# A change to a kernel

A Trainium2 kernel in raw Bass. Each change is traced through the code before it is run; then its result is given, and at the end why.

## The inputs

From the reference program:

~~~python
D_MODEL = 1024
BATCH = 1
SEQ = 512
DEPTH = 1
RET_HEADS = 8
RET_DK = 64
RET_DV = 128
RET_CHUNK = 128
DIFF_HEADS = 8
DIFF_DK = 64
DIFF_DV = 2 * DIFF_DK
Q_BLOCK = 128
EPS = 1e-6
RET_QK = RET_HEADS * RET_DK
RET_V = RET_HEADS * RET_DV
DIFF_QK = DIFF_HEADS * 2 * DIFF_DK
DIFF_V = DIFF_HEADS * DIFF_DV
IN_SPLITS = (RET_QK, RET_QK, RET_V, RET_V, DIFF_QK, DIFF_QK, DIFF_V, DIFF_V, D_MODEL, D_MODEL)
N_IN = 2 * RET_QK + 2 * RET_V + 2 * DIFF_QK + 2 * DIFF_V + 2 * D_MODEL
D_MIX = D_MODEL
A_HEAD_DIM = 64
A_HEADS = (D_MIX // 2) // A_HEAD_DIM
A_WIDTH = A_HEADS * A_HEAD_DIM
DILATED_PATTERNS = ((128, 1), (512, 4), (2048, 16))
BLOCK = 128
B_HEADS = 8
QK_NOPE_DIM = 64
QK_ROPE_DIM = 32
V_HEAD_DIM = (D_MIX - A_WIDTH) // B_HEADS
B_WIDTH = B_HEADS * V_HEAD_DIM
Q_LORA_RANK = 256
KV_LORA_RANK = 128
ROPE_THETA = 10000.0
REL_BUCKETS = 32
REL_MAX_DISTANCE = 2048
IN_COLS = sum(IN_SPLITS_2)
_drawn_inputs = setup_inputs
def setup_inputs(seed=0):
    out = dict(first_inputs(seed))
    for name, value in second_inputs(seed + 1).items():
        if name != "x":
            out[name + "_2"] = value
    return out
def setup_inputs(seed=0):
    import zlib
    import numpy as np
    out = dict(_drawn_inputs(seed))
    spreads = {}
    factors = {'norm_g': 3.206,
     'ret_norm_g': 8.0,
     'diff_q_norm_g': 8.0,
     'diff_k_norm_g': 8.0,
     'diff_lq1': 200.0,
     'diff_lk1': 53.648,
     'diff_lq2': 8.0,
     'diff_lk2': 8.0,
     'diff_sub_norm_g': 8.0,
     'rel_bias_2': 8.0,
     'norm_gain_2': 6.105,
     'a_q_gain_2': 8.0,
     'a_k_gain_2': 8.0,
     'q_c_gain_2': 8.0,
     'kv_c_gain_2': 8.0,
     'qn_gain_2': 8.0,
     'qr_gain_2': 8.0,
     'kn_gain_2': 8.0,
     'kr_gain_2': 8.0}
    for name, (base, spread) in spreads.items():
        noise = np.random.default_rng([zlib.crc32(name.encode()), seed]).standard_normal(out[name].shape)
        drawn = base * np.exp(spread * noise) if base else spread * noise
        out[name] = __import__('jax').numpy.asarray(drawn.astype(out[name].dtype))
    for name, factor in factors.items():
        out[name] = (out[name] * factor).astype(out[name].dtype)
    return out
~~~

## The kernel

This version passes the check below. Parts that the changes do not touch are left out, as marked.

~~~python
from contextlib import ExitStack
import math
import numpy as np
import concourse.bass as bass
from concourse import mybir
F32 = mybir.dt.float32
F32R = mybir.dt.float32r
I32 = mybir.dt.int32
ALU = mybir.AluOpType
ACT = mybir.ActivationFunctionType
AX = mybir.AxisListType
P = 128
S = 512
D = 1024
TT = S // P
KD = D // P
EPS = 1e-6
MASKED = -1.0e30
RH, RDK, RDV = 8, 64, 128
H, DK, DV = 8, 64, 128
N_IN = 9216
A_W = 512
QL, KVL, ROPE, NOPE = 256, 128, 32, 64
IN2 = 4 * A_W + QL + KVL + ROPE + A_W
LAM_INIT = 0.8 - 0.6
MLA_K = NOPE + ROPE
RAW_SLOTS, CHUNK = 2, 2
SPLIT_SLOTS = 4
NCOL = 44
TOP = 3.0e38
Z_CQ, Z_KCAT, Z_QLAT = 1536, 1536, 2304
RSQRT_MAGIC = 1597463007.0
ROUND_MAGIC = 1.5 * 2.0 ** 23
TWO_PI_PARTS = (6.28125, 0.00193023681640625, 5.0663948059082e-06, 9.8371e-10)
def plan():
    g = []
    g += [("w_in", 0, 512, KD, "queryT", 0)]
    g += [("w_in", 512 * i, 512, KD, "copy", 512 * i) for i in range(1, 4)]
    g += [("w_in", 7168 + 512 * i, 512, KD, "tanhT", 512 * i) for i in range(2)]
    g += [("w_in", 2048 + 512 * i, 512, KD, "gate", 512 * i) for i in range(2)]
    g += [("ret_w_o", 512 * i, 512, KD, "mixT", 512 * i) for i in range(2)]
    for what, pair in (("qk", 0), ("vg", 0), ("qk", 1), ("vg", 1), ("qk", 2), ("qk", 3), ("vg", 2), ("vg", 3)):
        c0, c1 = (3072, 4096) if what == "qk" else (5120, 6144)
        g += [("w_in", (c0 + 256 * pair, c1 + 256 * pair), 512, KD, what, pair)]
    g += [("w_in", 8192 + 512 * i, 512, KD, "tanhT", 512 * i) for i in range(2)]
    g += [("diff_w_o", 512 * i, 512, KD, "mixaddT", 512 * i) for i in range(2)]
    g += [("w_out", 512 * i, 512, KD, "residualT", 512 * i) for i in range(2)]
    g += [("w_in_2", 2048, 416, KD, "copy", Z_CQ)]
    g += [("w_in_2", 512 * i, 512, KD, "copy", 512 * i) for i in range(2)]
    g += [("w_uq_2", 384 * i, 384, QL // P, "copy", Z_QLAT + 384 * i) for i in range(2)]
    g += [("w_in_2", 1024, 512, KD, "copy", 1024)]
    g += [("w_ukv_2", 512 * i, 512, KVL // P, "copykv", 512 * i) for i in range(2)]
    g += [("w_in_2", 1536, 512, KD, "gateT", 0), ("w_in_2", 2464, 512, KD, "gateT", 512)]
    g += [("w_out_2", 512 * i, 512, KD, "residualT", 512 * i) for i in range(2)]
    return g
GROUPS = plan()
NG = len(GROUPS)
NK = [g[3] for g in GROUPS]
SLAB0 = [sum(NK[:i]) for i in range(NG)]
GROUP_OF = [g for g in range(NG) for _ in range(NK[g])]
# ... lines 61 to 68 stand in the diff
TANHS = [g for g in range(NG) if GROUPS[g][4] == "tanhT"]
G_RET_OUT, G_DIFF_OUT, G_OUT, G_LAYER2, G_UQ, G_UKV, G_OUT2 = 8, 20, 22, 24, 27, 30, 34
G_ROW, G_LAM, G_RET0, G_RET, G_LAT, G_CT, G_VALUES, G_GATES = 1, 2, 3, 4, 24, 26, 29, 32
G_QD, G_DIFF, G_DIFF0, G_DIFF1 = 10, 11, 11, 19
G_QK, G_VG = (10, 12, 14, 15), (11, 13, 16, 17)
HEAD_NORM = {10: 0, 12: 1, 14: 2, 15: 3, 25: 0, 26: 512}
TURNED = {G_RET_OUT: 8, G_DIFF_OUT: 16}
TURN0 = {g: KD * i for i, g in enumerate(TURNED)}
# ... lines 77 to 83 stand in the diff
            return max(0, n0 + (n1 - n0) * (v - v0 + 1) // (v1 - v0))
    return DIFF_STEPS[-1][1]
def turn_count(w, i):
    return 2 * w + 2 - i
HEAD_SUMS = {5: 0, 8: 1, 11: 2, 14: 3}
NORM_STEPS = range(15, 31, 2)
OUT_NORM_STEPS = range(10, 42, 4)
FIRST_TURN = TT * KD + 8
SQUARES_AT = {1: 0, 2: 1, 4: 2, 6: 3}
def keys_spread_at(w):
    v = next(v for v in range(300) if diff_due(v) >= 10 * (w - 1) + 4) if w else FIRST_TURN + TT
    return 2 * math.ceil((v / TT + 5.6) / 2)
KEYS_SPREAD = {keys_spread_at(w): w for w in range(H)}
RET_SLAB = SLAB0[G_RET0]
RET_STEPS = 4 * (RH // 2 + 1)
def ret_step_of(s):
    n = s - RET_SLAB
    return divmod(n, 4) if 0 <= n < RET_STEPS else (None, None)
def in_diff(g):
    return G_DIFF0 <= g <= G_DIFF1
HEAD_STEPS = 3 * (4 * H + 2) + 1
HEADS_FIRST = 23
def heads_slot_of(g, k):
    return TT * (SLAB0[g] + k - SLAB0[G_VALUES])
def heads_due(v):
    return max(0, min(HEAD_STEPS, v - HEADS_FIRST + 1))
def since_gates(g, k, t):
    e = heads_slot_of(g, k) + t
    for gg in (G_GATES, G_GATES + 1):
        end = heads_slot_of(gg, KD)
        if -TT <= e - end <= TT:
            return gg, e - end
    return None, None
def in_heads(g):
    return G_VALUES <= g <= G_OUT2
def in_steps(g):
    return in_diff(g) or in_heads(g)
def turn_at(n):
    p, c = divmod(n + 5, 4)
    if not 1 <= p < H:
        return None
    if p < H // 2:
        return (p, c - 2) if c >= 2 else None
    return p, c
def turn_number(p, c):
# ... lines 129 to 138 left out
NORMED_INPUT = [g[0] in ("w_in", "w_in_2") for g in GROUPS]
def shape_constants():
# ... lines 141 to 156 left out
    count = sum(((dd % r == 0) & (dd // r <= w // r)).astype(int) for w, r in ((128, 1), (512, 4), (2048, 16)))
# ... lines 158 to 169 left out
def build(nc, a):
    with ExitStack() as ctx:
        def sb(name, shape, dt, scope=ctx):
            return scope.enter_context(nc.sbuf_tensor(name, shape, dt))
        def sem(name):
            return ctx.enter_context(nc.semaphore(name))
# ... lines 176 to 186 left out
        with ExitStack() as scope:
            z_sb = sb("z_sb", [P, TT, 3072], F32, scope)
# ... lines 189 to 243 left out
        rms = sb("rms", [P, 2, 2, TT], F32)
# ... lines 245 to 248 left out
        squares_1 = [bias[:, i, :] for i in range(2)]
        angles = gateT[:, 2, :]
        k_sums = gateT[:, 3, 0:32]
        probs = sgd_sb[:, :, :].rearrange("p (n j) s -> p n j s", j=2)
        onehot = prob[0:32, 0, :, :].rearrange("p a b -> p (a b)")[:, 0:640]
        logc = prob[0:H, 1, :, :].rearrange("p a b -> p (a b)")[:, 0:640]
        bias_row = tmp[0:H, :, :].rearrange("p a b -> p (a b)")[:, 0:640]
        bias_dram = nc.dram_tensor("bias_dram", [H, 640], F32)
        rms_dram = nc.dram_tensor("rms_dram", [2, S], F32)
        Z = [ctx.enter_context(nc.psum_tensor(f"Z{i}", [P, 512], F32)) for i in range(4)]
        A = [ctx.enter_context(nc.psum_tensor(f"A{i}", [P, 512], F32)) for i in range(4)]
        kdec_c, qdec_c, chunk_c, freq_c = small[:, 0:8], small[:, 8:16], small[:, 16:20], small[:, 20:36]
        rms_ready, rms_out, rms_in_row = sem("rms_ready"), sem("rms_out"), sem("rms_in_row")
        mix_tanh, m_high, m_low = sem("mix_tanh"), sem("m_high"), sem("m_low")
        x2_high, x2_low, x2_square, x2_sum, x2_mm = (sem(n) for n in ("x2_high", "x2_low", "x2_square", "x2_sum", "x2_mm"))
        pair_out, pair_gated, pair_hi, pair_lo = sem("pair_out"), sem("pair_gated"), sem("pair_hi"), sem("pair_lo")
        h_turned, h_qk, h_mm, h_max, h_exp = sem("h_turned"), sem("h_qk"), sem("h_mm"), sem("h_max"), sem("h_exp")
        h_inv, h_pt, h_pt_out, h_o = sem("h_inv"), sem("h_pt"), sem("h_pt_out"), sem("h_o")
        row_spread, row_turned, row_evicted, pair_first = (sem(n) for n in ("row_spread", "row_turned", "row_evicted", "pair_first"))
        w_first, x_hi, x_lo = sem("w_first"), sem("x_hi"), sem("x_lo")
        x_loaded = [sem(f"x_loaded{t}") for t in range(TT)]
        xt_loaded = [sem(f"xt_loaded{i}") for i in range(5)]
        q_scaled = sem("q_scaled")
        g_loaded, c_loaded, d_loaded, warm = sem("g_loaded"), sem("c_loaded"), sem("d_loaded"), sem("warm")
        x_again, causal_in, row_out = sem("x_again"), sem("causal_in"), sem("row_out")
        dil_in = [sem(f"dil_in{i}") for i in range(4)]
        out_done = sem("out_done")
        raw_ready = [sem("raw_ready0"), sem("raw_ready1")]
        hi_ready, lo_ready, slab_used, z_ready = sem("hi_ready"), sem("lo_ready"), sem("slab_used"), sem("z_ready")
        z_by_act, z_by_dve, th_ready, th_used = sem("z_by_act"), sem("z_by_dve"), sem("th_ready"), sem("th_used")
        t_ready, t_hi, t_lo = sem("t_ready"), sem("t_hi"), sem("t_lo")
        sq_ready, sq_used, src_ready = sem("sq_ready"), sem("sq_used"), sem("src_ready")
        acc_ready = sem("acc_ready")
        cols_ready, lam_dots, lam_exps, lam_ready = sem("cols_ready"), sem("lam_dots"), sem("lam_exps"), sem("lam_ready")
        row_mm, row_ready, o_normed = sem("row_mm"), sem("row_ready"), sem("o_normed")
        gated, head_normed = sem("gated"), sem("head_normed")
        r_t, r_turned, r_s, r_u, r_i = (sem(n) for n in ("r_t", "r_turned", "r_s", "r_u", "r_i"))
        r_kf, r_pf, r_sf = sem("r_kf"), sem("r_pf"), sem("r_sf")
        r_xe, q_latent = sem("r_xe"), sem("q_latent")
        qk_t, qk_out, bias_r = sem("qk_t"), sem("qk_out"), sem("bias_r")
        q_hi, q_lo, k_hi, k_lo, k_in = sem("q_hi"), sem("q_lo"), sem("k_hi"), sem("k_lo"), sem("k_in")
        s_mm, s_max, s_exp, s_comb = sem("s_mm"), sem("s_max"), sem("s_exp"), sem("s_comb")
        s_inv, s_scaled = sem("s_inv"), sem("s_scaled")
        gd_tanh, o_squared = sem("gd_tanh"), sem("o_squared")
        p_t, p_out, o_mm, o_out = sem("p_t"), sem("p_out"), sem("o_mm"), sem("o_out")
        lat_square, lat_summed = sem("lat_square"), sem("lat_summed")
# ... lines 295 to 305 stand in the diff
            if s == SLAB0[g] + NK[g] - 1:
                eng.wait_ge(z_ready, 4 * (g + 1))
            else:
                eng.wait_ge(slab_used, s - g + 1)
        LAG = 2
        def tanh_of(g):
            return sgd_sb if g > G_DIFF else sg_sb
        def block_of(g, t):
            return GROUPS[g][5] // P + t
        def mixed(k):
            return (m_hi[:, k, :], m_lo[:, k, :]) if k < KD // 2 else (oT_hi[:, k - KD // 2, :], oT_lo[:, k - KD // 2, :])
        def normed(g, t):
            if g >= G_LAYER2:
                return z_sb[:, t, HEAD_NORM[g]:HEAD_NORM[g] + 512].rearrange("p (b c) -> p b c", b=2)
            c0 = 256 * HEAD_NORM[g]
            return z_sb[:, t, 0:2048].rearrange("p (b c) -> p b c", b=2)[:, :, c0:c0 + 256]
        def diff_qk_bank(w, i):
            return A[2] if w else A[2 + i]
        def stack_slot(w, j):
            return 2 * (w % 2) + j
        halves = (slice(0, DK), slice(DK, P))
        def diff_probs(j, n, w):
            return x_sb[:, n % 4, 512 * j:512 * j + w]
        LATENT_SQUARES = [("q", i) for i in range(2 * TT)] + [("k", t) for t in range(TT)]
        sin_k = lam_v[:, 0, :].rearrange("p (t f) -> p t f", t=TT)
        cos_k = lam_v[:, 1, :].rearrange("p (t f) -> p t f", t=TT)
        sin_q, cos_q = ([gateT[:, 2, 128 * j + 64 * i:128 * j + 64 * (i + 1)].rearrange("p (t f) -> p t f", t=TT)
                         for i in range(2)] for j in range(2))
        q4 = z_sb[:, :, Z_QLAT:Z_QLAT + 768].rearrange("p t (h e) -> p t h e", h=H)
        def turn_gain(g, k):
            return cols[:, TURNED[g] + k:TURNED[g] + k + 1]
        def diff_values(h):
            return z_sb[:, :, 2048 + 128 * h:2048 + 128 * h + 128]
        def head_source(p, c):
            if p < H // 2:
                return z_sb[:, :, 512 * c + P * p:512 * c + P * (p + 1)]
            c0 = (Z_KCAT if c % 2 else Z_QLAT) + MLA_K * (2 * (p - H // 2) + c // 2)
            return z_sb[:, :, c0:c0 + MLA_K]
        def head_rows(p, j):
            return slice(DK * j, DK * (j + 1)) if p < H // 2 else slice(0, MLA_K)
        def head_slot(p, j):
            return 2 * (p % 2) + (j if p >= H // 2 else 0)
        def head_values(p, j, kb):
            if p < H // 2:
                return z_sb[:, kb, 1024 + P * p + 64 * j:1024 + P * p + 64 * (j + 1)]
            c0 = P * (2 * (p - H // 2) + j) + NOPE
# ... lines 352 to 368 left out
        def o_raw(p):
            if p < 3:
                return gateT[:, 4 + p, :]
            return z_sb[:, p - 3, 0:512] if p < 7 else z_sb[:, 0, 512:1024]
# ... lines 373 to 376 left out
        def _(sp):
            def chunk(c):
                g, k, n = CHUNKS[c]
                name, col, width = GROUPS[g][0:3]
                if c >= RAW_SLOTS:
                    sp.wait_ge(lo_ready, CHUNK_START[c - RAW_SLOTS] + CHUNKS[c - RAW_SLOTS][2])
                if GROUPS[g][4] in ("qk", "vg"):
# ... lines 384 to 450 left out
                            shifted = bass.AP(tensor=v.tensor, offset=640 * (2 * p + j), ap=[[1, P], [1, S]])
                            slot = 2 * (p % 2) + j
                            sp.dma_start(head_bias(slot), shifted).then_inc(dil_in[slot], 16)
                chunk(c)
            for i in range(2):
                for t in range(TT):
                    sp.wait_ge(z_by_dve, dve_evacs[NG - 2 + i] + t + 1)
                    kb = block_of(NG - 2 + i, t)
                    sp.dma_start(a["out"][P * kb:P * (kb + 1), :], x2T[:, kb, :]).then_inc(out_done, 16)
            sp.wait_ge(out_done, 16 * 2 * TT)
        @block.scalar
        def _(act):
            count = {"t": 0, "th": 0, "acc": 0}
            def hi(s):
                g, c = GROUP_OF[s], CHUNK_OF[s]
                width = GROUPS[g][2]
                if s == 0:
                    act.wait_ge(w_first, 16)
                else:
                    act.wait_ge(raw_ready[c % RAW_SLOTS], RAW_DUE[c])
                if s >= SPLIT_SLOTS:
                    slab_freed(act, s - SPLIT_SLOTS)
                act.copy(w_hi[:, s % SPLIT_SLOTS, 0:width],
                         raw[:, c % RAW_SLOTS, s - CHUNK_START[c], 0:width]).then_inc(hi_ready, 1)
            def take(g, t):
                _, _, width, _, kind, arg = GROUPS[g]
                if kind != "gateT":
                    act.wait_ge(z_ready, 4 * g + t + 1)
                if kind == "queryT":
                    act.copy(qT[:, t, :], Z[t][:, :]).then_inc(z_by_act, 1)
                elif kind == "qk":
                    if g == G_RET_OUT + 2 and t == 0:
                        act.wait_ge(z_by_dve, dve_evacs[G_RET_OUT + 2])
                    act.activation(normed(g, t), Z[t][:, :].rearrange("p (b c) -> p b c", b=2), ACT.Copy,
                                   scale=rms[:, 0, 0, t:t + 1]).then_inc(z_by_act, 1)
                elif kind == "copy":
                    if g == G_LAT:
                        act.copy(z_sb[:, t, arg:arg + width], Z[t][:, 0:width]).then_inc(z_by_act, 1)
                    elif NORMED_INPUT[g]:
                        layer = int(g >= G_LAYER2)
                        act.wait_ge(rms_ready, layer + 1)
                        act.activation((z_ret if g < G_RET else z_sb)[:, t, arg:arg + width], Z[t][:, 0:width], ACT.Copy,
                                       scale=rms[:, layer, 0, t:t + 1]).then_inc(z_by_act, 1)
                    else:
                        act.copy(z_sb[:, t, arg:arg + width], Z[t][:, 0:width]).then_inc(z_by_act, 1)
# ... lines 496 to 503 stand in the diff
                        act.wait_ge(th_used, 8)
                    else:
                        act.wait_ge(z_by_dve, dve_evacs[G_VG[arg - 1]] + t + 3)
                    act.activation(tmp[:, t % 2, 0:256], Z[t][:, 256:512], ACT.Tanh,
                                   scale=rms[:, 0, 1, t:t + 1]).then_inc(gd_tanh, 1)
                elif kind in ("gate", "gateT"):
                    if kind == "gateT":
                        if count["th"] > 2 * TT:
                            act.wait_ge(th_used, count["th"] - 1)
                        act.wait_ge(z_by_dve, dve_evacs[g] + t + 1)
                        act.activation(tmp[:, t % 2, :], gateT[:, arg // P + t, :], ACT.Tanh,
                                       scale=0.5).then_inc(th_ready, 1)
                    else:
                        if count["th"] >= TT:
                            act.wait_ge(th_used, count["th"] - TT + 1)
                        act.activation(gate_th[:, t, :], Z[t][:, :], ACT.Tanh,
                                       scale=rms[:, 0, 1, t:t + 1]).then_inc(th_ready, 1)
                    count["th"] += 1
            def turned(dst, gain):
                act.wait_ge(t_ready, count["t"] + 1)
                act.activation(dst, A[count["t"] % 4][:, :], ACT.Copy, scale=gain).then_inc(t_hi, 1)
                count["t"] += 1
            def x_high(k):
                act.wait_ge(xt_loaded[XT_DMA[k]], 16)
                act.activation(hT_hi[:, k, :], xT[:, k, :], ACT.Copy, scale=cols_in[:, k:k + 1]).then_inc(x_hi, 1)
            def row_squares():
                for t in range(TT):
                    act.wait_ge(x_loaded[t], 16)
                    act.activation(o_sb[:, t, :], x_sb[:, t, :], ACT.Square,
                                   accum_out=acc[:, t:t + 1]).then_inc(acc_ready, 1)
            def rms_written(layer):
                act.wait_ge(rms_ready, layer + 1)
                act.dma_start(rms_dram[layer, :].rearrange("(t p) -> p t", p=P), rms[:, layer, 0, :],
                              allow_slow_non_contiguous=True).then_inc(rms_out, 16)
            def rms_read(layer):
                act.wait_ge(rms_out, 16 * (layer + 1))
                row = rms_dram[layer:layer + 1, :]
                act.dma_start(rms_row[:, :], row.to_broadcast([P, S])).then_inc(rms_in_row, 16)
            def mix_row(g, t):
                act.wait_ge(z_by_dve, dve_evacs[g] + t + 1)
                th = tanh_of(g)[:, block_of(g, t), :]
                act.activation(th, th, ACT.Tanh, scale=0.5).then_inc(mix_tanh, 1)
            def mixed_high(k):
                act.wait_ge(gated, k + 1)
                act.activation(mixed(k)[0], mT[:, k, :], ACT.Copy, scale=0.5).then_inc(m_high, 1)
            def input_high(k):
                g, t = G_OUT + k // TT, k % TT
                act.wait_ge(z_by_dve, dve_evacs[g] + t + 1)
                act.activation(hT_hi[:, k, :], x2T[:, k, :], ACT.Copy, scale=cols[:, 24 + k:25 + k]).then_inc(x2_high, 1)
            def input_square(k):
                g, t = G_OUT + k // TT, k % TT
                act.wait_ge(z_by_dve, dve_evacs[g] + t + 1)
                act.activation(gateT[:, k, :], x2T[:, k, :], ACT.Square).then_inc(x2_square, 1)
            def compressed_squares(t):
                if t == 0:
                    act.wait_ge(z_by_act, act_evacs[G_LAT + 1])
                scratch = (tmp[:, 0, :], tmp[:, 1, :], pT[:, 0, 0, :], pT[:, 0, 1, :])[t]
                for i, (c0, c1) in enumerate(((0, 256), (256, 384), (384, 416))):
                    act.activation(scratch[:, c0:c1], z_sb[:, t, Z_CQ + c0:Z_CQ + c1], ACT.Square,
                                   accum_out=acc[:, 8 + 4 * i + t:9 + 4 * i + t]).then_inc(acc_ready, 1)
            def latent_square(q):
                what, i = LATENT_SQUARES[q]
                if what == "k":
                    act.wait_ge(z_by_act, act_evacs[G_UKV + 2])
                elif q == 0:
                    act.wait_ge(z_by_act, act_evacs[G_UQ + 2])
# ... lines 570 to 574 left out
                else:
                    t, half = divmod(i, 2)
                    src = z_sb[:, t, Z_QLAT + 384 * half:Z_QLAT + 384 * (half + 1)]
                    dst = tmp[:, q % 2, 0:384]
                act.activation(dst, src, ACT.Square).then_inc(lat_square, 1)
            def retention(s):
                r, step = ret_step_of(s)
                if step == 0 and r < RH // 2:
                    act.wait_ge(r_t, r + 1)
                    act.activation(kT[:, r % 2, :], A[2][:, :], ACT.Copy, scale=RDK ** -0.5).then_inc(r_turned, 1)
                if step == 2 and r:
                    act.wait_ge(c_loaded, 32)
                    for hh in range(2):
                        h = 2 * (r - 1) + hh
                        act.wait_ge(r_i, h + 1)
                        act.activation(o_sb[:, :, RDV * h:RDV * (h + 1)],
                                       A[2 + hh][:, :].rearrange("p (t e) -> p t e", t=TT), ACT.Copy,
                                       scale=qdec_c[:, h:h + 1]).then_inc(r_xe, 1)
            def diff_queries(w):
# ... lines 594 to 596 left out
                act.activation(q_once[:, :], diff_qk_bank(w, 0)[:, :], ACT.Copy, scale=cols[:, 35:36]).then_inc(qk_out, 1)
# ... lines 598 to 600 left out
                for j, half in enumerate(halves):
                    act.copy(q_stack[half, stack_slot(w, j), :], q_once[half, :]).then_inc(q_hi, 1)
            def diff_keys(w):
# ... lines 604 to 606 left out
                act.activation(k_once[:, :], diff_qk_bank(w, 1)[:, :], ACT.Copy, scale=cols[:, 36:37]).then_inc(qk_out, 1)
# ... lines 608 to 610 left out
                act.copy(keys_once[:, 0, :], k_once[:, :]).then_inc(k_hi, 1)
            def diff():
                N = 4 * H
                for n in range(N + 4):
                    h, i = divmod(n, 4)
                    if n < N:
                        for j in range(2):
                            act.wait_ge(s_max, 2 * n + j + 1)
                            p = diff_probs(j, n, P * (i + 1))
                            act.activation(p, p, ACT.Exp, bias=nmax[:, j, n:n + 1], scale=-1.0,
# ... lines 621 to 633 left out
            def heads_turned(p, c):
# ... lines 635 to 638 left out
                act.activation((kT if c % 2 else qT)[0:K, slot, :], bank[0:K, :], ACT.Copy, scale=gain).then_inc(h_qk, 1)
            def heads():
                N = 4 * H
                def pair_spread(p):
                    act.wait_ge(h_inv, p + 1)
                    r = rinv[:, 4 * p:4 * p + 4, :].rearrange("p i j -> p (i j)").unsqueeze(2).broadcast_to([P, 8, 64])
                    act.copy(o_raw(p).rearrange("p (n e) -> p n e", e=64), r).then_inc(row_spread, 1)
                def pair_row(p):
                    act.wait_ge(row_turned, p + 1)
                    act.copy(o_raw(p), row_bank(p)[:, :]).then_inc(row_evicted, 1)
                def split(n):
                    if n in SPLIT_STEP:
# ... lines 651 to 655 left out
                        act.wait_ge(z_ready, 4 * G_GATES if p < 3 else 4 * G_OUT2)
                        act.copy(pair_split(p)[0], o_raw(p)).then_inc(pair_hi, 1)
                def exps(n, j):
                    w = P * (n % 4 + 1)
                    act.wait_ge(h_max, 2 * n + j + 1)
                    act.activation(probs[:, n % 4, j, 0:w], probs[:, n % 4, j, 0:w], ACT.Exp, bias=nmax[:, j, n:n + 1],
                                   scale=-1.0, accum_out=rsum[:, n, j:j + 1]).then_inc(h_exp, 1)
# ... lines 663 to 680 left out
            def heads_slot(g, k, steps):
# ... lines 682 to 689 left out
                for t in range(TT):
# ... lines 691 to 697 left out
                    if k == NK[g] - 1 and GROUPS[g][4] != "gateT":
# ... lines 699 to 716 left out
            act.activation(tmp[:, 1, 0:1], tmp[:, 0, 0:1], ACT.Copy, scale=1.0)
# ... lines 718 to 726 left out
            act.activation(cols[:, 35:36], cols_in[:, 35:36], ACT.Copy, scale=DK ** -0.5)
            steps, head_steps = diff(), heads()
            for g in range(NG + 1):
                n = NK[g] if g < NG else 0
# ... lines 731 to 737 left out
                if g and not in_steps(g - 1):
                    retention((SLAB0[g] if g < NG else 0) - 1)
# ... lines 740 to 796 left out
        def _(pool):
# ... lines 798 to 803 left out
            def lo(s):
                g, c = GROUP_OF[s], CHUNK_OF[s]
                width = GROUPS[g][2]
# ... lines 807 to 819 left out
            def retention(s):
                r, step = ret_step_of(s)
                if step == 1 and r < RH // 2:
                    if r == 0:
                        pool.wait_ge(c_loaded, 32)
                        pool.wait_ge(z_by_act, act_evacs[2])
# ... lines 826 to 838 left out
            def key_square(t):
                if 0 <= t < TT:
                    pool.wait_ge(z_by_act, act_evacs[G_CT] + t + 1)
                    square(z_sb[:, t, 512:1024], 512, squares_2)
# ... lines 843 to 926 left out
            def diff_slot(g, k, steps):
# ... lines 928 to 931 left out
                for half in range(2):
                    if normed_in(g) and 2 * k + half in SQUARES_AT:
                        t = SQUARES_AT[2 * k + half]
                        pool.wait_ge(z_by_act, act_evacs[g - 1] + t + 1)
# ... lines 936 to 939 left out
            for g in range(NG + 1):
                n = NK[g] if g < NG else 0
# ... lines 942 to 953 left out
                for k in range(3, n):
                    lo(SLAB0[g] + k)
                    retention(SLAB0[g] + k - 3)
                    if g and g - 1 in HEAD_NORM and k < 7:
                        t = k - 3
                        pool.wait_ge(z_by_act, act_evacs[g - 1] + t + 1)
                        square(normed(g - 1, t), 512, squares_2)
        @block.vector
        def _(dve):
# ... lines 963 to 1005 left out
            def row_rms(layer):
                if layer:
                    dve.wait_ge(x2_mm, 1)
                    sums, scale = A[3][:, 0:TT], 2.0 / D
                else:
                    dve.wait_ge(acc_ready, TT)
                    sums, scale = acc[:, 0:TT], 1.0 / D
                link(dve.tensor_scalar(rs_a[:, 0:TT], sums, scale, EPS, ALU.mult, ALU.add))
                rsqrt(TT)
                link(dve.tensor_copy(rms[:, layer, 0, :], rstd[:, 0:TT]))
                dve.tensor_scalar(rms[:, layer, 1, :], rstd[:, 0:TT], 0.5, None, ALU.mult).then_inc(rms_ready, 1)
            def queries_scaled():
                dve.wait_ge(z_by_act, act_evacs[1])
                dve.wait_ge(rms_in_row, 16)
                for p in range(RH // 2):
                    dve.tensor_tensor(qT[:, p, :], qT[:, p, :], rms_row[:, :], ALU.mult).then_inc(q_scaled, 1)
            def mixed_low(k):
                dve.wait_ge(m_high, k + 1)
                hi_, lo_ = mixed(k)
                dve.scalar_tensor_tensor(lo_, mT[:, k, :], 0.5, hi_, ALU.mult, ALU.subtract).then_inc(m_low, 1)
            def input_low(k):
                dve.wait_ge(x2_high, k + 1)
                dve.scalar_tensor_tensor(hT_lo[:, k, :], x2T[:, k, :], cols[:, 24 + k:25 + k], hT_hi[:, k, :],
                                         ALU.mult, ALU.subtract).then_inc(x2_low, 1)
            def input_sum(k):
                dve.wait_ge(x2_square, k + 1)
                last = dve.tensor_tensor(gateT[:, 0, :], gateT[:, 0, :], gateT[:, k, :], ALU.add)
                if k < KD - 1:
                    link(last)
                else:
                    last.then_inc(x2_sum, 1)
            def sum_squares(out, view):
                dve.wait_ge(sq_ready, count["sq"] + 1)
                dve.tensor_reduce(out, view, AX.X, ALU.add).then_inc(sq_used, 1)
                count["sq"] += 1
            def head_sums(t, bufs):
                buf = bufs[count["sq"] % len(bufs)]
                sum_squares(stat[:, 8 * t:8 * t + 8], buf.rearrange("p (h e) -> p h e", h=8))
            def head_scale(g):
                dve.wait_ge(sq_used, count["sq"])
                link(dve.tensor_scalar(rs_a[:, 0:32], stat[:, 0:32], 1.0 / DK, EPS, ALU.mult, ALU.add))
                for part in range(4):
                    rsqrt(32, (part,))
                    if part < 3:
                        yield
                for t in range(TT):
                    yield
                    zz = normed(g, t).rearrange("p b (h e) -> p b h e", e=DK)
                    r = rstd[:, 8 * t:8 * t + 8].rearrange("p (b h) -> p b h", b=2).unsqueeze(3).broadcast_to([P, 2, 4, DK])
                    dve.tensor_tensor(zz, zz, r, ALU.mult).then_inc(head_normed, 1)
                yield
            def head_norm(g, squares, turns):
                for t in range(TT):
                    head_sums(t, squares)
                if turns:
                    for k in range(3):
                        turned(cT_lo[:, k, :], cT_hi[:, k, :], cols[:, 32 + k:33 + k])
                for _ in head_scale(g):
# ... lines 1064 to 1073 stand in the diff
                    dve.scalar_tensor_tensor(o_sb[:, t, 256 * arg:256 * (arg + 1)], tmp[:, t % 2, 0:256], 1.0, Z[t][:, 256:512],
                                             ALU.add, ALU.mult).then_inc(z_by_dve, 1)
                    return
                if kind == "gate":
                    count["th"] += 1
                    dve.wait_ge(th_ready, count["th"])
                    th = gate_th[:, t, :]
                    dve.scalar_tensor_tensor(th, th, 1.0, zt, ALU.add, ALU.mult).then_inc(z_by_dve, 1)
                    if t == TT - 1:
                        dve.wait_ge(o_normed, 4 * (arg // 512 + 1))
                        for u in range(TT):
                            dve.wait_ge(z_by_dve, dve_evacs[g] + u + 1)
                            o = o_sb[:, u, arg:arg + 512]
                            dve.scalar_tensor_tensor(o, o, rms[:, 0, 0, u:u + 1], gate_th[:, u, :], ALU.mult,
                                                     ALU.mult).then_inc(th_used, 1)
                    return
                dve.wait_ge(z_ready, 4 * g + t + 1)
                kb = block_of(g, t)
                if kind == "tanhT":
                    dve.wait_ge(rms_in_row, 16)
                    dve.tensor_tensor(tanh_of(g)[:, kb, :], zt, rms_row[:, :], ALU.mult).then_inc(z_by_dve, 1)
                elif kind == "mixT":
                    dve.wait_ge(mix_tanh, kb + 1)
                    dve.scalar_tensor_tensor(mT[:, kb, :], sg_sb[:, kb, :], 1.0, zt, ALU.add,
                                             ALU.mult).then_inc(z_by_dve, 1)
                elif kind == "mixaddT":
                    dve.wait_ge(mix_tanh, KD + kb + 1)
                    dve.scalar_tensor_tensor(gate_th[:, t, :], sgd_sb[:, kb, :], 1.0, zt, ALU.add,
                                             ALU.mult).then_inc(z_by_dve, 1)
                    if t == TT - 1:
                        for u in range(TT):
                            dve.wait_ge(z_by_dve, dve_evacs[g] + u + 1)
                            m = mT[:, block_of(g, u), :]
                            dve.tensor_tensor(m, m, gate_th[:, u, :], ALU.add).then_inc(gated, 1)
                elif kind == "residualT":
                    if g == G_OUT and t == 0:
                        dve.wait_ge(x_again, 16 * TT)
                    dve.tensor_tensor(x2T[:, kb, :], x2T[:, kb, :], zt, ALU.add).then_inc(z_by_dve, 1)
            def gate_row(g, t):
                if t == 0:
                    dve.wait_ge(rms_in_row, 32)
                    if g > G_GATES:
                        dve.wait_ge(pair_lo, 3)
                dve.wait_ge(z_ready, 4 * g + t + 1)
                dve.tensor_tensor(gateT[:, GROUPS[g][5] // P + t, :], Z[t][:, :], rms_row[:, :],
                                  ALU.mult).then_inc(z_by_dve, 1)
            def gate_last(g, t):
                count["th"] += 1
                dve.wait_ge(th_ready, count["th"])
                gt = gateT[:, GROUPS[g][5] // P + t, :]
                dve.scalar_tensor_tensor(gt, tmp[:, t % 2, :], 1.0, gt, ALU.add, ALU.mult).then_inc(th_used, 1)
            def diff_heads_normed(half):
# ... lines 1126 to 1136 left out
                link(dve.tensor_tensor(r4, r4, rms[:, 0, 0, :].unsqueeze(2).broadcast_to([P, TT, H // 2]), ALU.mult))
# ... lines 1138 to 1195 left out
            def diff():
                N = 4 * H
                for n in range(N + 4):
# ... lines 1199 to 1222 left out
                    if i == 3 and n >= 7:
                        hd = h - 1
                        dve.wait_ge(o_squared, TT * (hd + 1))
                        if hd % 2 == 0:
                            dve.wait_ge(z_by_dve, dve_evacs[G_VG[hd // 2] + 1])
# ... lines 1228 to 1252 left out
            def diff_slot(g, k, steps, norms):
# ... lines 1254 to 1257 left out
                for t in range(TT):
# ... lines 1259 to 1264 left out
                    if v + t - TT * KD * (G_VG[3] - G_DIFF0) in OUT_NORM_STEPS:
# ... lines 1266 to 1322 left out
            def heads_slot(g, k, steps, norms):
                v = heads_slot_of(g, k)
                for t in range(TT):
# ... lines 1326 to 1332 left out
                    if k == NK[g] - 1:
                        if GROUPS[g][4] == "gateT":
# ... lines 1335 to 1354 left out
            def latent_start():
# ... lines 1356 to 1368 left out
                for i, width in enumerate((QL, KVL, ROPE)):
                    v = rs_a[:, 4 * i:4 * i + 4]
                    link(dve.tensor_tensor(v, acc[:, 8 + 4 * i:12 + 4 * i], rms[:, 1, 0, :], ALU.mult))
                    link(dve.tensor_tensor(v, v, rms[:, 1, 0, :], ALU.mult))
# ... lines 1373 to 1375 left out
                link(dve.tensor_tensor(r, r, rms[:, 1, 0, :].unsqueeze(1).broadcast_to([P, 3, TT]), ALU.mult))
                for t in range(TT):
                    for i, (c0, c1) in enumerate(((0, 256), (256, 384))):
                        zz = z_sb[:, t, Z_CQ + c0:Z_CQ + c1]
                        dve.tensor_scalar(zz, zz, rstd[:, 4 * i + t:4 * i + t + 1], None, ALU.mult).then_inc(src_ready, 1)
                    dve.scalar_tensor_tensor(k_rope[:, t, :], z_sb[:, t, Z_CQ + 384:Z_CQ + 416],
                                             rstd[:, 8 + t:9 + t], rope_g[:, 1, :], ALU.mult,
                                             ALU.mult).then_inc(latent, 1) if t == 3 else \
                        link(dve.scalar_tensor_tensor(k_rope[:, t, :], z_sb[:, t, Z_CQ + 384:Z_CQ + 416],
# ... lines 1385 to 1391 left out
            k4 = z_sb[:, :, Z_KCAT:Z_KCAT + 768].rearrange("p t (h e) -> p t h e", h=H)
# ... lines 1393 to 1431 left out
            for g in range(NG):
# ... lines 1433 to 1489 left out
        def _(pe):
# ... lines 1491 to 1503 left out
            def retention(s):
                r, step = ret_step_of(s)
                p = None if r is None else r - 1
                if step == 0 and r < RH // 2:
                    if r == 0:
                        pe.wait_ge(z_by_act, act_evacs[2])
# ... lines 1510 to 1541 left out
                if step == 2 and r:
                    pe.wait_ge(z_by_act, act_evacs[3 + p // 2])
# ... lines 1544 to 1548 left out
                            last = pe.matmul(A[2 + hh][:, cc], ret_f[:, p % 2, hh, cc], z_ret[:, c, v0:v0 + P],
                                             start=False, stop=c == TT - 1, skip_group_check=True)
                        last.then_inc(r_i, 1)
                if step == 3 and r < RH // 2:
                    pe.wait_ge(r_kf, r + 1)
                    pe.wait_ge(z_by_act, act_evacs[3 + r // 2])
                    if r:
                        pe.wait_ge(r_xe, 2 * r)
                    for c in range(3):
                        for hh in range(2):
                            v0 = 1024 + 256 * r + P * hh
                            last = pe.matmul(A[3][RDK * hh:RDK * (hh + 1), P * c:P * (c + 1)],
                                             kd_f[:, r % 2, c, RDK * hh:RDK * (hh + 1)], z_ret[:, c, v0:v0 + P],
                                             start=True, stop=True)
                    last.then_inc(r_u, 1)
            def diff_turn(w, i):
                c0 = 1024 * i + P * w
                at = 1 - i
                if 4 * w - 5 + at > 0:
                    pe.wait_ge(p_out, 4 * w - 5 + at)
                elif at and w:
                    pe.wait_ge(qk_out, 3)
                if w % 2 == 0:
                    pe.wait_ge(head_normed, TT * (w // 2 + 1))
                for t in range(TT):
                    last = pe.transpose(diff_qk_bank(w, i)[:, P * t:P * (t + 1)], z_sb[:, t, c0:c0 + P], ident[:, :])
                last.then_inc(qk_t, 1)
            def diff():
                N = 4 * H
                def scores(n):
                    h = n // 4
                    if n % 4 == 0:
                        pe.wait_ge(q_lo, 2 * h + 2)
                        pe.wait_ge(k_in, 64 * (h + 1))
                    if n:
                        pe.wait_ge(s_max, 2 * n)
                    for i in (0, 1) if n % 4 == 0 else (n % 4,):
                        for j in range(2):
                            bank, keys = A[j][:, score_columns(i, True)], slice(0, P * (i + 1))
                            slot = stack_slot(h, j)
                            q = q_stack[:, slot, P * i:P * (i + 1)]
                            pe.matmul(bank, q, k_stack[:, slot, 0, keys], start=True, stop=False)
                            pe.matmul(bank, q, k_stack[:, slot, 1, keys], start=False, stop=True).then_inc(s_mm, 1)
                def outputs(m):
                    hm, im = divmod(m, 4)
                    pe.wait_ge(p_out, m + 1)
# ... lines 1595 to 1601 stand in the diff
                                         start=kb == 0, stop=kb == im)
                    last.then_inc(o_mm, 1)
                def turn_probs(m):
                    pe.wait_ge(s_comb, m + 1)
                    if m:
                        pe.wait_ge(p_out, m)
                    job, mi = divmod(m + 1, 4)
                    if mi in (0, 1) and 0 < job + 1 < H:
                        pe.wait_ge(qk_out, 2 * (job + 1) + mi + 1)
                    for kb in range(m % 4 + 1):
                        kk = slice(P * kb, P * (kb + 1))
                        last = pe.transpose(A[2][:, kk], diff_probs(0, m, S)[:, kk], ident[:, :])
                    last.then_inc(p_t, 1)
                pe.wait_ge(lam_ready, 1)
                scores(0)
                for n in range(N + 4):
                    h, i = divmod(n, 4)
                    if 0 <= n - LAG < N:
                        turn_probs(n - LAG)
                    if 0 <= n - 3 < N and i != 3:
                        outputs(n - 3)
                    yield
                    if i in (0, 1) and h + 1 < H:
                        diff_turn(h + 1, 1 - i)
                        yield
                    if n + 1 < N and i != 0:
                        scores(n + 1)
                    if 0 <= n - 3 < N and i == 3:
                        outputs(n - 3)
                    yield
            last_turn = []
            def heads_turn(p, c):
                if turn_number(p, c) == 1:
                    last_turn.clear()
                if last_turn:
                    pe.wait_ge(*last_turn.pop())
                if (p, c) == (H // 2, 0):
                    pe.wait_ge(q_latent, 1)
                src = head_source(p, c)
                K = P if p < H // 2 else MLA_K
                bank = A[3] if turn_number(p, c) == 1 else A[2]
                for t in range(TT):
                    last = pe.transpose(bank[0:K, P * t:P * (t + 1)], src[:, t, :], ident[:, :])
                last.then_inc(h_turned, 1)
                last_turn.append((h_qk, turn_number(p, c) + 1))
            def heads():
# ... lines 1648 to 1678 left out
                def outputs(p, blocks):
                    pe.wait_ge(h_pt_out, 2 * (4 * p + blocks[-1]) + 2)
                    if p == 0:
                        pe.wait_ge(z_by_act, act_evacs[G_VALUES + 1])
# ... lines 1683 to 1732 left out
            def project(g):
                _, _, width, nk, kind, _ = GROUPS[g]
# ... lines 1735 to 1740 left out
                if g == 0:
                    pe.wait_ge(x_hi, 1)
                    pe.wait_ge(hi_ready, 1)
                    for t in range(TT):
                        pe.matmul(Z[t][:, :], w_hi[:, 0, P * t:P * (t + 1)], hT_hi[:, 0, :], start=True, stop=False)
                    pe.wait_ge(x_lo, 1)
                    for t in range(TT):
                        pe.matmul(Z[t][:, :], w_hi[:, 0, P * t:P * (t + 1)], hT_lo[:, 0, :], start=False, stop=False)
                    pe.wait_ge(lo_ready, 1)
                    for t in range(TT):
                        last = pe.matmul(Z[t][:, :], w_lo[:, 0, P * t:P * (t + 1)], hT_hi[:, 0, :], start=False, stop=False)
                    last.then_inc(slab_used, 1)
                for k in range(0 if g else 1, nk):
# ... lines 1754 to 1777 left out
                    for t in range(TT):
# ... lines 1779 to 1781 left out
                        if BY_COLUMN[g]:
                            r_hi, r_lo = mixed(k) if G_OUT <= g < G_OUT + 2 else (a_hi[:, k, :], a_lo[:, k, :])
                            last = mm3(Z[t][:, :], w_hi[:, sl, tt], w_lo[:, sl, tt], r_hi, r_lo, k == 0, k == nk - 1)
                        else:
                            last = mm3(Z[t][:, 0:width], a_hi[:, k0 + k, tt], a_lo[:, k0 + k, tt],
                                       w_hi[:, sl, 0:width], w_lo[:, sl, 0:width], k == 0, k == nk - 1)
                        if k == nk - 1:
                            last.then_inc(z_ready, 1)
# ... lines 1790 to 1810 left out
                    if g == G_CT and 3 <= k < 6:
                        if k == 3:
                            pe.wait_ge(src_ready, 8)
                        turn(z_sb[:, :, Z_CQ:Z_CQ + 384], k - 3)
# ... lines 1815 to 1818 left out
            for g in range(NG):
# ... lines 1820 to 1857 left out
~~~

## The check

Each version is built for the chip and then run in the instruction-level simulator with its race detector on. The run must end, and the outputs must be finite and agree with the reference within bounds. A version can fail by a data race, a semaphore race, a deadlock, NaN or inf, wrong values, a read of memory that it has not written, or a refusal by the build. The simulator fills memory that was never written with NaN and refuses most reads of bytes that still belong to an earlier tile.

## Change 1, to the kernel above

~~~diff
--- before.py
+++ after.py
@@ -61,8 +61,7 @@
 CHUNKS = [(g, k, min(CHUNK, NK[g] - k)) for g in range(NG) for k in range(0, NK[g], CHUNK)]
 CHUNK_OF = [c for c, (_, _, n) in enumerate(CHUNKS) for _ in range(n)]
 CHUNK_START = [SLAB0[g] + k for g, k, _ in CHUNKS]
-BY_ACT = [g[4] in ("copy", "copykv", "queryT", "qk", "vg") for g in GROUPS]
-BY_DVE = [g[4] == "vg" or not act for g, act in zip(GROUPS, BY_ACT)]
+BY_ACT = [g[4] in ("copy", "copykv", "queryT", "qk") for g in GROUPS]
 DMAS = [len(GROUPS[g][1]) if GROUPS[g][4] in ("qk", "vg") else 1 for g, _, _ in CHUNKS]
 RAW_DUE = [16 * sum(DMAS[c % RAW_SLOTS:c + 1:RAW_SLOTS]) for c in range(len(CHUNKS))]
 BY_COLUMN = [g[4].endswith("T") for g in GROUPS]
@@ -77,7 +76,7 @@
 TURN_LAT = KD * len(TURNED)
 XT_DMA = [0, 1, 2, 2, 3, 3, 4, 4]
 WARM = 4
-DIFF_STEPS = ((52, 0), (98, 11), (158, 31), (184, 45), (198, 49), (222, 61), (228, 62), (272, 86))
+DIFF_STEPS = ((52, 0), (98, 11), (158, 31), (198, 49), (272, 86))
 def diff_due(v):
     for (v0, n0), (v1, n1) in zip(DIFF_STEPS, DIFF_STEPS[1:]):
         if v < v1:
@@ -295,11 +294,11 @@
         trig_in, trig, latent = sem("trig_in"), sem("trig"), sem("latent")
         dve_chain, pool_chain = sem("dve_chain"), sem("pool_chain")
         act_evacs = [sum(4 for g in range(n) if BY_ACT[g]) for n in range(NG + 1)]
-        dve_evacs = [sum(4 for g in range(n) if BY_DVE[g]) for n in range(NG + 1)]
+        dve_evacs = [sum(4 for g in range(n) if not BY_ACT[g]) for n in range(NG + 1)]
         def z_freed(eng, g, t):
             if BY_ACT[g]:
                 eng.wait_ge(z_by_act, act_evacs[g] + t + 1)
-            if BY_DVE[g]:
+            if not BY_ACT[g]:
                 eng.wait_ge(z_by_dve, dve_evacs[g] + t + 1)
         def slab_freed(eng, s):
             g = GROUP_OF[s]
@@ -496,8 +495,6 @@
                 elif kind == "copykv":
                     act.copy(m_sb[:, t, arg:arg + width], Z[t][:, 0:width]).then_inc(z_by_act, 1)
                 elif kind == "vg":
-                    act.activation(z_sb[:, t, 2048 + 256 * arg:2304 + 256 * arg], Z[t][:, 0:256], ACT.Copy,
-                                   scale=rms[:, 0, 0, t:t + 1]).then_inc(z_by_act, 1)
                     if t >= 2:
                         act.wait_ge(z_by_dve, dve_evacs[g] + t - 1)
                     elif g == G_DIFF:
@@ -1064,10 +1061,13 @@
                     pass
             def take(g, t):
                 _, _, width, _, kind, arg = GROUPS[g]
-                if not BY_DVE[g]:
+                if BY_ACT[g]:
                     return
                 zt = Z[t][:, :]
                 if kind == "vg":
+                    dve.wait_ge(z_ready, 4 * g + t + 1)
+                    dve.tensor_scalar(z_sb[:, t, 2048 + 256 * arg:2304 + 256 * arg], Z[t][:, 0:256], rms[:, 0, 0, t:t + 1], None,
+                                      ALU.mult)
                     dve.wait_ge(gd_tanh, arg * TT + t + 1)
                     if g == G_DIFF and t == 0:
                         dve.wait_ge(t_lo, TURN0[G_RET_OUT] + KD)
@@ -1595,7 +1595,7 @@
                     if im == 0 and hm:
                         pe.wait_ge(o_out, hm)
                     if im == 0 and hm % 2 == 0:
-                        pe.wait_ge(z_by_act, act_evacs[G_VG[hm // 2] + 1])
+                        pe.wait_ge(z_by_dve, dve_evacs[G_VG[hm // 2] + 1])
                     for kb in range(im + 1):
                         kk = slice(P * kb, P * (kb + 1))
                         last = pe.matmul(A[3][:, DV * im:DV * (im + 1)], pT[:, 0, m % 2, kk], diff_values(hm)[:, kb, :],
~~~

### Trace

1. The hunks in order.
- `BY_ACT` loses "vg", so groups 11, 13, 16 and 17 no longer count in `act_evacs`. `BY_DVE` goes, and `not BY_ACT` takes its place.
- `DIFF_STEPS` drops the knots (184,45), (222,61) and (228,62). This moves `diff_due` and `KEYS_SPREAD`.
- `dve_evacs` and `z_freed` use the new predicate.
- ACT's vg branch loses the copy of `Z[t][:, 0:256]` into `z_sb` and its `z_by_act` increment.
- DVE's `take` gains a wait on `z_ready` and a `tensor_scalar` from `Z[t][:, 0:256]` to `z_sb[:, t, 2048+256*arg : 2304+256*arg]`, with no increment.
- PE's `outputs` waits on `z_by_dve` in place of `z_by_act`.

2. Counts. The old `BY_DVE` was true for vg and for every non-ACT group. The new `not BY_ACT` is true for the same set, so `dve_evacs` has the same values. For `z_by_act`, four increments per vg group vanish and `act_evacs` falls by four at each of those groups. For group 12, `act_evacs[12]` counts groups 0-3 and 10, which is 20. ACT has then posted exactly 20, because group 11 posts none. Waits such as `pool.wait_ge(z_by_act, act_evacs[g - 1] + t + 1)` name qk groups and stay exact. Late groups such as `act_evacs[G_LAT + 1]` shift with the increments.

3. Freeing the Z banks. Can PE overwrite `Z[t]` while ACT still reads it? `z_freed` for vg waits only for `z_by_dve` at `dve_evacs[g] + t + 1`. That increment sits on the `scalar_tensor_tensor` issued after `dve.wait_ge(gd_tanh, arg * TT + t + 1)`, and `gd_tanh` is posted on completion of ACT's tanh. ACT's only read of the bank is therefore behind the increment. The wait on `z_by_act` that disappears has no access left to guard.

4. The new `tensor_scalar` has no increment. Does the `z_by_dve` of the following instruction cover it? The Trainium skill's PSUM page calls the VectorE queue strict FIFO, and its VectorE page says the next op does not start until the pipe empties, except that one not held can start earlier; neither makes that a visibility fence for a dependent same-engine read. Here the next DVE instruction reads `tmp` and `Z[t][:, 256:512]` and writes `o_sb`, none of it produced by the `tensor_scalar`. The reader of the new bytes is PE, after the later instruction's completion increment. For vg 0 it waits for `dve_evacs[12]`, so all four t are posted, and three further DVE pairs follow the first copy. For t=3 only the final pair matters: the copy of 256 columns is issued first and the same-sized fused op completes after it. Coverage rests on in-order completion of one streaming engine; the pages do not spell that out as a fence. It remains a small residual risk.

5. Inputs and legality of the new op. `rms[:, 0, 0, t:t+1]` is an fp32 [P,1] scalar written by DVE in `row_rms(0)` and already used by DVE in the gate groups. There is one PSUM tensor input, and the output is fp32 SBUF. Both cover 128 partitions and 256 columns. For arg=3 the columns are 2816:3072, inside 3072. `z_ready` at `4*g + t + 1` is posted by the last matmul of block t. The arithmetic equals the old Copy with scale.

6. Overwrite hazards in `z_sb`. Before vg 0, ACT's qk branch waits for `dve_evacs[G_RET_OUT + 2]` ahead of its first `z_sb` write. Does DVE's write need the same? DVE made those evacuations itself, and PE's `z_ready` for group 11 follows the freeing of group 10's banks, hence ACT's group 10 copies. The qk columns 0:2048 are disjoint from 2048:3072. In layer 2, ACT writes columns from 1536 after `z_ready` of later groups, and PE reaches those only after freeing the vg banks through `z_by_dve`. Nothing open is seen there. Any storage shared with `z_sb` is in left-out lines.

7. PSUM bank sharing. After `z_ready` reaches `4*g+t+1`, DVE reads `Z[t][:, 0:256]` and ACT may read `Z[t][:, 256:512]` for tanh. No line orders the two reads. Before, ACT did both and DVE came after `gd_tanh`. The Trainium skill's PSUM page says different engines on one bank and quadrant collide on silicon, reads against reads included. The bytes are disjoint and both accesses are reads, so there is no memory-value race. Whether the simulator's detector reports two reads of one bank is not shown by any line. This is a real hardware exposure and the main threat to a pass.

8. Circular waits. For vg at t=0, DVE waits for `z_ready`, copies, then waits for `gd_tanh`. ACT's tanh needs `z_ready` and, from t=2, `dve_evacs[g] + t - 1`, which is block t-2 finished. At t=2 that is one evacuation and at t=3 two. At t=0 of later pairs it waits for an earlier vg group. ACT never waits on the new copy of the same t, so no cycle arises.

9. PE's moved wait. `outputs(m)` for hm=6 (m=24) runs at n=27. Heads below 7 take 10 yields each, so it falls near step 69, due near 70. The new line gives 49 + 37*(v-197)//74 >= 70 at v=239. Group 17's slots end at v=224, so its evacuations come earlier in the order. For hm=4, n=19 needs about 50, at v=199; group 16 ends at 192. For hm=2, about 30 falls near v=155; group 13 ends at 96. For hm=0, about 10 falls near v=95; group 11 ends at 32. Every wait has its producer earlier.

10. Schedule. From v=197 to 221 the old and new `diff_due` agree: at 200 both give 50. Between 158 and 184 the new one lags by up to about three steps, and near 228 it leads by about two. Normed inputs still precede their turns: `diff_turn(4)` near step 31 is due about v=160 in both versions. `diff_turn(6)` near step 51 is due about v=201, while group 15's norm steps end by v=190.

11. `KEYS_SPREAD`. For w=5, the first v with due >= 44 moves from 182 to 186, so 186/4 + 5.6 = 52.1 gives 54 in place of 52. For w=4 the value is 48 both times, for w=6 it is 58, and for w=7 it is 64. Keys stay distinct. Head 5's scores come at step 49, v=199, slab about 50. Reaching the spread at 54 needs the preceding chunk at 52, which waits for `lo_ready` 50, hence slabs only up to about 45. That should not block on slab 50, though the issuing lines are left out.

12. Weighing. No counting error, lost wait or cycle is found. The riskiest new access is DVE's read of `Z[t][:, 0:256]` beside ACT's tanh: against the next matmuls it is closed by `z_by_dve` after `gd_tanh`, but against ACT no line closes it. Since both are reads of disjoint columns, the version is expected to pass, with a reported bank conflict as the leading alternative.

Verdict before the run: it passes the check (chance of passing: 70 in 100).

### Result

The version failed with a data race.

~~~text
PsumBankConflict: PSUM bank conflict (core 0): Activation READ(Z0) and the earlier DVE READ(Z0) both use PSUM bank 0, partitions 0-31, and nothing orders them: the earlier instruction is DVE instruction #162 and engine Activation is only synchronized with DVE instructions through #144.
Prior Instruction I-3372 : DVE TensorScalarPtr wait:S[z_ready]>=45 out=[dt.float32@z_sb_set+2048:[[12288, 128], [1, 256]]] in=[dt.float32@Z0_set:[[512, 128], [1, 256]], dt.float32@rms_set:[[16, 128], [1, 1]]] op0=AluOpType.mult reverse0=False op1=AluOpType.bypass reverse1=False apply_transpose=False is_tensor_scalar_addr=False is_scalar_tensor_tensor=False is_tensor_tensor_scan=False negate_second_output=False 
Current Instruction I-936 : ACT Activation wait:S[th_used]>=8 out=[dt.float32@tmp_set:[[1024, 128], [1, 256]]] in=[dt.float32@Z0_set+256:[[512, 128], [1, 256]], 0, dt.float32@rms_set+4:[[16, 128], [1, 1]], 0] func=ActivationFunctionType.Tanh  update:S[gd_tanh]++1
~~~

## Why change 1 failed

Another version passed the same check. Against the failing version:

~~~diff
--- before.py
+++ after.py
@@ -1065,12 +1065,11 @@
                     return
                 zt = Z[t][:, :]
                 if kind == "vg":
-                    dve.wait_ge(z_ready, 4 * g + t + 1)
-                    dve.tensor_scalar(z_sb[:, t, 2048 + 256 * arg:2304 + 256 * arg], Z[t][:, 0:256], rms[:, 0, 0, t:t + 1], None,
-                                      ALU.mult)
                     dve.wait_ge(gd_tanh, arg * TT + t + 1)
                     if g == G_DIFF and t == 0:
                         dve.wait_ge(t_lo, TURN0[G_RET_OUT] + KD)
+                    dve.tensor_scalar(z_sb[:, t, 2048 + 256 * arg:2304 + 256 * arg], Z[t][:, 0:256], rms[:, 0, 0, t:t + 1], None,
+                                      ALU.mult)
                     dve.scalar_tensor_tensor(o_sb[:, t, 256 * arg:256 * (arg + 1)], tmp[:, t % 2, 0:256], 1.0, Z[t][:, 256:512],
                                              ALU.add, ALU.mult).then_inc(z_by_dve, 1)
                     return
~~~

The failing pair is ACT's tanh and DVE's new copy in group 11, block 0. I-3372 waits `z_ready>=45`, which is 4*11+0+1, and reads `Z[t][:, 0:256]`. I-936 reads columns 256:512 of the same Z0.

ACT's `take` also waits for `z_ready` at 4*g+t+1, so one matmul increment can release both. Its further wait at this block, `th_used>=8`, covers older gate work: the message puts ACT's knowledge of DVE at #144, and the copy is #162. DVE waits for `gd_tanh` only after issuing the copy, so neither engine is behind the other on that bank.

The deciding rule is in the Trainium skill's PSUM page: two engines may not use one bank and 32-partition quadrant at once, reads and disjoint columns included. The message applies the same rule.

The repair puts `tensor_scalar` after `dve.wait_ge(gd_tanh, arg * TT + t + 1)`. ACT's read has then completed. The dropped `z_ready` wait is implied, because the tanh itself waited for it. The later `z_by_dve` still frees the bank. This is a cure, not a silencing.

A chip would be harmed whenever the two reads overlap: the page measured an error and mostly wrong data for ScalarE-read with VectorE-read. How often they overlap here is not run.

The trace in hindsight. Step 7 found the exact pair and stated that "No line orders the two reads", yet said no line shows whether the detector reports two reads of one bank. Step 12 then discounted it because "both are reads of disjoint columns". That reason is the false one: the PSUM page it had just cited includes both reads against reads and disjoint columns. The check names data races without mentioning PSUM banks, and the result shows that the simulator reports this conflict as one. With `dve.wait_ge(gd_tanh, ...)` printed below the new `tensor_scalar`, and both engines gated by the same `z_ready` value, the conflict followed before the run.

Step 8 is slightly narrow: the wait `dve_evacs[G_VG[arg - 1]] + t + 3` applies at t=1 as well as t=0 of later pairs, without creating a cycle. The counts in steps 2, 9, 10 and 11 hold on recount, apart from rounding and slips of one step. The residual doubt of step 4, a `tensor_scalar` with no increment of its own, stands in the passing version too and was not reported there; on the chip it is not run.

To carry over. When a PSUM read moves from one engine to another, check that a semaphore orders it against every remaining access of that bank and quadrant by other engines, reads of other columns included. A shared wait on the matmul orders neither reader behind the other.
